# A change to a kernel

A Trainium2 kernel in raw Bass. Each change is traced through the code before it is run; then its result is given, and at the end why.

## The inputs

From the reference program:

~~~python
D_MODEL = 1024
BATCH = 1
SEQ = 1024
DEPTH = 1
CHUNK = 64
NORM_EPS = 1e-6
ROPE_THETA = 500000.0
HEAD_DIM = 64
ATT_HEADS = (D_MODEL // 2) // HEAD_DIM
ATT_KV_HEADS = ATT_HEADS // 4
Q_PER_KV = ATT_HEADS // ATT_KV_HEADS
ATT_ROT_DIM = HEAD_DIM // 4
IDX_HEADS = 8
IDX_DIM = 32
IDX_ROT_DIM = IDX_DIM // 4
TOPK_MAX = 256
Q_BLOCK = 128
ATT_WIDTH = ATT_HEADS * HEAD_DIM
MLSTM_HEAD_DIM = 128
MLSTM_HEADS = (D_MODEL // 2) // MLSTM_HEAD_DIM
MLSTM_WIDTH = MLSTM_HEADS * MLSTM_HEAD_DIM
CONV_WIDTH = 4
MIX_WIDTH = ATT_WIDTH + MLSTM_WIDTH
PROJ_SIZES = (
    ATT_WIDTH,
    ATT_KV_HEADS * HEAD_DIM,
    ATT_KV_HEADS * HEAD_DIM,
    IDX_HEADS * IDX_DIM,
    IDX_DIM,
    IDX_HEADS,
    MLSTM_WIDTH,
    MLSTM_WIDTH,
    MLSTM_WIDTH,
    MLSTM_HEADS,
    MLSTM_HEADS,
    MLSTM_WIDTH,
)
PROJ_WIDTH = sum(PROJ_SIZES)
N_EXPERTS = 32
TOP_K = 4
EXPERT_DIM = D_MODEL
SWIGLU_ALPHA = 1.702
SWIGLU_LIMIT = 7.0
EXPERT_BLOCK = 128
_drawn_inputs = setup_inputs
def setup_inputs(seed: int = 0) -> dict:
    key = jax.random.key(seed)
    ks = jax.random.split(key, 20)
    def nrm(k, shape, scale):
        return jax.random.normal(k, shape, jnp.float32) * scale
    return {
        'x': nrm(ks[0], (BATCH, SEQ, D_MODEL), 1.0),
        'mix_norm_w': 1.0 + nrm(ks[1], (DEPTH, D_MODEL), 0.02),
        'w_in': nrm(ks[2], (DEPTH, D_MODEL, PROJ_WIDTH), D_MODEL ** -0.5),
        'conv_w': nrm(ks[3], (DEPTH, CONV_WIDTH, 2 * MLSTM_WIDTH), CONV_WIDTH ** -0.5),
        'conv_b': nrm(ks[4], (DEPTH, 2 * MLSTM_WIDTH), 0.02),
        'igate_b': nrm(ks[5], (DEPTH, MLSTM_HEADS), 0.1),
        'fgate_b': 3.0 + nrm(ks[6], (DEPTH, MLSTM_HEADS), 0.5),
        'mlstm_norm_w': 1.0 + nrm(ks[7], (DEPTH, MLSTM_WIDTH), 0.02),
        'w_out': nrm(ks[8], (DEPTH, MIX_WIDTH, D_MODEL), MIX_WIDTH ** -0.5),
        'ffn_norm_w': 1.0 + nrm(ks[9], (DEPTH, D_MODEL), 0.02),
        'router_w': nrm(ks[10], (DEPTH, D_MODEL, N_EXPERTS), D_MODEL ** -0.5),
        'router_b': nrm(ks[11], (DEPTH, N_EXPERTS), 0.01),
        'w_gate_up': nrm(ks[12], (DEPTH, N_EXPERTS, D_MODEL, 2 * EXPERT_DIM), D_MODEL ** -0.5),
        'b_gate_up': nrm(ks[13], (DEPTH, N_EXPERTS, 2 * EXPERT_DIM), 0.02),
        'w_down': nrm(ks[14], (DEPTH, N_EXPERTS, EXPERT_DIM, D_MODEL), EXPERT_DIM ** -0.5),
        'b_down': nrm(ks[15], (DEPTH, N_EXPERTS, D_MODEL), 0.02),
        'final_norm_w': 1.0 + nrm(ks[16], (D_MODEL,), 0.02),
    }
def setup_inputs(seed=0):
    import zlib
    import numpy as np
    out = dict(_drawn_inputs(seed))
    spreads = {}
    factors = {'igate_b': 8.0, 'b_gate_up': 5.338, 'b_down': 6.181, 'final_norm_w': 2.856}
    for name, (base, spread) in spreads.items():
        noise = np.random.default_rng([zlib.crc32(name.encode()), seed]).standard_normal(out[name].shape)
        drawn = base * np.exp(spread * noise) if base else spread * noise
        out[name] = jnp.asarray(drawn.astype(out[name].dtype))
    for name, factor in factors.items():
        out[name] = (out[name] * factor).astype(out[name].dtype)
    return out
~~~

## The kernel

This version passes the check below. Parts that the changes do not touch are left out, as marked.

~~~python
from contextlib import ExitStack
import numpy as np
import concourse.bass as bass
from concourse import mybir
F32 = mybir.dt.float32
F32R = mybir.dt.float32r
I32 = mybir.dt.int32
U32 = mybir.dt.uint32
ALU = mybir.AluOpType
ACT = mybir.ActivationFunctionType
AX = mybir.AxisListType
P = 128
T = 1024
D = 1024
NT = T // P
KC = D // P
EPS = 1e-6
CHUNK = 64
HEADS, HD, KVH = 8, 64, 2
IH, ID = 8, 32
# ... lines 21 to 33 left out
MAIN, OVER = P, P // 4
# ... lines 35 to 51 left out
CONST = {}
def constants():
    parts, at = [], 0
# ... lines 55 to 125 left out
class Semaphores:
    def __init__(self, sem):
# ... lines 128 to 142 left out
        self.p_ht = sem("p_ht")
# ... lines 144 to 147 left out
        self.g_zero = sem("g_zero")
# ... lines 149 to 152 left out
        self.a_iqhi = sem("a_iqhi")
        self.v_iqlo = sem("v_iqlo")
        self.a_gate = sem("a_gate")
# ... lines 156 to 158 left out
        self.a_iwt = sem("a_iwt")
        self.p_is = sem("p_is")
        self.a_relu = sem("a_relu")
# ... lines 162 to 171 left out
        self.g_rq = sem("g_rq")
# ... lines 173 to 186 left out
        self.a_nd = sem("a_nd")
        self.p_in = sem("p_in")
# ... lines 189 to 201 left out
        self.p_s = sem("p_s")
        self.v_msk = sem("v_msk")
# ... lines 204 to 212 left out
        self.a_qkhi = sem("a_qkhi")
        self.p_fold = sem("p_fold")
        self.v_qklo = sem("v_qklo")
        self.a_wohi = sem("a_wohi")
        self.g_wolo = sem("g_wolo")
        self.v_wolo = sem("v_wolo")
# ... lines 219 to 275 left out
def build(nc, I, out):
    def scratch(name, shape, dt):
        return nc.dram_tensor(name, shape, dt, kind="Internal").ap()
    with ExitStack() as ctx:
# ... lines 280 to 283 left out
        def at(name, offset, shape, dt=F32):
            n = 4 * int(np.prod(shape[1:]))
            assert base + offset + n <= limit, (name, offset, n, limit - base)
            used[name] = (offset, offset + n)
            return nc.alloc_sbuf_tensor_at(name, shape, dt, offset=base + offset)
        def sem(name):
            return ctx.enter_context(nc.semaphore(name))
        KB = 1024
# ... lines 292 to 296 left out
        def const(name, p0=0, p1=None, c0=0, c1=None):
            a, rows, w = CONST[name]
            return cst[p0:rows if p1 is None else p1, a + c0:a + (w if c1 is None else c1)]
        ident = const("ident")
# ... lines 301 to 308 left out
        iwc = column(NT * IH).rearrange("p (t h) -> p t h", t=NT)
# ... lines 310 to 317 left out
        H0 = R0
        W0 = H0 + 64 * KB
        Q0 = W0 + 24 * KB
        M0 = Q0 + 24 * KB
        MVB = 4 * NT * MH * (MD + 1)
        V0 = M0 + 4 * 8 * (T + 4)
        S0 = V0 + MVB
        SCW = sum(P * (i + 1) for i in range(2, NT))
        X0 = S0 + 4 * SCW
        G0 = X0 + 12 * KB
        ht_hi = at("ht_hi", H0, [P, KC, T], F32R)
        ht_lo = at("ht_lo", H0 + 32 * KB, [P, KC, T], F32R)
        w_raw = at("w_raw", W0, [P, 2, KC, P])
        w_hi = at("w_hi", W0 + 8 * KB, [P, 2, KC, P], F32R)
        w_lo = at("w_lo", W0 + 16 * KB, [P, 2, KC, P], F32R)
        qt = at("qt", Q0, [P, 4, T])
        kt = at("kt", Q0 + 16 * KB, [P, T])
        vtok = at("vtok", Q0 + 20 * KB, [P, NT, P])
        xt = at("xt", M0, [P, XBUF, D])
        xn = at("xn", Q0, [P, XBUF, D])
        wnb = at("wnb", Q0 + 16 * KB, [P, D])
        mqk = at("mqk", M0, [P, 8, T + 4])
        rbuf = at("rbuf", M0, [P, 2, T])
        mvtok = at("mvtok", V0, [P, NT, MH, MD + 1])
        rope_i = at("rope_i", V0, [P, 2, T])
        rtmp = at("rtmp", V0 + 8 * KB, [P, T])
# ... lines 344 to 351 stand in the diff
        qtmp = at("qtmp", X0 + 8 * KB, [P, T])
        row_i = at("row_i", M0 + 24 * KB, [P, T])
        row_f = at("row_f", M0 + 28 * KB, [P, T])
        row_t = at("row_t", G0, [P, T])
        row_b = at("row_b", V0 + 12 * KB, [P, T])
        iwt = at("iwt", M0 + 8 * KB, [P, T])
        vtmp = at("vtmp", X0, [P, 2, T])
        stack = at("stack", M0 + 12 * KB, [P, T])
        mrow = at("mrow", M0 + 16 * KB, [P, T])
        carry = at("carry", M0 + 20 * KB, [P, T])
        cmul = at("cmul", X0 + 8 * KB, [P, T])
        ctmp = at("ctmp", G0 + 4 * KB, [P, T])
        mixt = at("mixt", H0, [P, KC, T])
        HW = MH * (MD + 1)
        m_kw = at("m_kw", W0 + 18 * KB, [P, 2, MH, P])
        m_sc = at("m_sc", W0 + 2 * KB, [P, MH, P])
        m_ex = at("m_ex", W0 + 4 * KB, [P, MH, P])
        m_w = at("m_w", W0 + 6 * KB, [P, MH, P])
        m_h = at("m_h", W0 + 8 * KB, [P, MH, P])
        m_hn = at("m_hn", W0 + 10 * KB, [P, MH, P])
        m_mt = at("m_mt", W0 + 12 * KB, [P, MH, P])
        m_o = at("m_o", W0 + 14 * KB, [P, 2, MH, P])
        m_in = at("m_in", H0 + 32 * KB, [P, MH, MD + 1])
        m_nd = at("m_nd", H0 + 32 * KB + 2080, [P, MH, MD + 1])
        m_up = at("m_up", H0 + 32 * KB + 4160, [P, MH, MD + 1])
        m_n = at("m_n", H0 + 32 * KB + 6240, [P, MH, MD + 1])
        state = at("state", H0 + 32 * KB + 8320, [P, MH, MD + 1])
# ... lines 379 to 393 stand in the diff
        x2 = at("x2", H0 + 56 * KB, [P, 2, D])
        h2 = at("h2", W0, [P, 2, D])
        h2t = at("h2t", W0 + 8 * KB, [P, 2, KC, P])
# ... lines 397 to 403 left out
        slots = at("slots", H0 + 92 * KB, [P, 2 + MAIN + NT])
        earlier = at("earlier", H0 + 93 * KB, [P, P], F32R)
        every = at("every", H0 + 93 * KB + 512, [P, P], F32R)
        fresh = at("fresh", H0 + 94 * KB, [P, E, NT])
        upto = at("upto", H0 + 95 * KB, [P, E, NT], F32R)
# ... lines 409 to 475 left out
        ps = ctx.enter_context(nc.psum_tensor("ps", [P, 8, 512], F32))
        def pair(b):
            return ps[:, b:b + 2, :].rearrange("p b n -> p (b n)")
# ... lines 479 to 487 left out
        ld_x, ld_w, st_mo = (s.ld_x0, s.ld_x1), (s.ld_w0, s.ld_w1), (s.st_mo0, s.st_mo1)
        fts = feature_tiles()
# ... lines 490 to 495 stand in the diff
            def nth(self, per, k):
                return self.loop * (self.a * per) + (self.b * per + k)
# ... lines 498 to 507 left out
        def _(sp):
# ... lines 509 to 531 left out
            for f in range(2, NFT):
# ... lines 533 to 535 left out
                if f == 5:
                    sp.wait_ge(s.a_relu, 48)
                    sp.wait_ge(s.p_is, 48)
                    sp.dma_start(rope_q[:], I["c_rope_q"]).then_inc(s.ld_rope, 16)
            for j in range(4):
                sp.wait_ge(s.a_ev, FT_MO + j + 1)
                sp.dma_start(mo_d[j], vtmp[:, (FT_MO + j) % 2, :]).then_inc(st_mo[j % 2], 16)
            sp.wait_ge(st_mo[0], 32)
            sp.wait_ge(st_mo[1], 32)
# ... lines 545 to 558 left out
            for t in range(NT + 1):
# ... lines 560 to 563 left out
                if t >= 1:
                    rows = slice((t - 1) * P, t * P)
                    sp.wait_ge(s.v_x2, t)
                    sp.dma_start(x2_d[rows, :], x2[:, (t - 1) % 2, :]).then_inc(st_x[(t - 1) % 2], 16)
                    sp.wait_ge(s.v_h2, t)
                    sp.dma_start(h2_d[rows, :], h2[:, (t - 1) % 2, :]).then_inc(st_h[(t - 1) % 2], 16)
            sp.dma_start(slots[:], I["c_slots"]).then_inc(s.ld_bias, 16)
            for h in range(2):
                rows = slice(E * h, E * h + E)
                sp.dma_start(braw[rows, 0:2 * D], I["b_gate_up"][0, :, :]).then_inc(s.ld_bias, 16)
                sp.dma_start(braw[rows, 2 * D:3 * D], I["b_down"][0, :, :]).then_inc(s.ld_bias, 16)
# ... lines 575 to 633 left out
        def _(gp):
            conv = Steps(gp, s.g_conv)
            def convolve(n):
# ... lines 637 to 642 left out
                elif step % 2 == 1:
# ... lines 644 to 650 left out
            for f in range(NFT):
                gp.wait_ge(s.a_whi, f + 1)
                if f >= 2:
# ... lines 654 to 663 stand in the diff
                    gp.wait_ge(s.v_score, 6 * 9)
                    gp.wait_ge(s.v_gate, 12)
                    gp.wait_ge(s.p_iwt, 1)
                    gp.wait_ge(s.p_mcol, 1)
                    nc.gpsimd.memset(mqk[:, :, 0:4], 0.0).then_inc(s.g_zero, 1)
                    gp.wait_ge(s.v_ra, 3)
                    nc.gpsimd.memset(mvtok[:, :, :, MD:MD + 1], 1.0).then_inc(s.g_zero, 1)
                if FT_Q + 2 <= f <= FT_K + 2:
                    j = f - 2 - FT_Q
                    ft = qt[:, j, :] if j < 4 else kt[:]
                    gp.wait_ge(s.ld_rope, 32)
                    gp.wait_ge(s.a_rq, j + 1)
                    nc.gpsimd.tensor_tensor(qtmp[:], qtmp[:], rope_q[:, 1, :], ALU.mult).then_inc(s.g_rq, 1)
                    nc.gpsimd.tensor_tensor(ft, ft, rope_q[:, 0, :], ALU.mult).then_inc(s.g_rq, 1)
                    gp.wait_ge(s.g_rq, 3 * j + 2)
                    nc.gpsimd.tensor_tensor(ft, ft, qtmp[:], ALU.add).then_inc(s.g_rq, 1)
                if f == FT_MQK + 2:
                    gp.wait_ge(s.g_rq, 15)
# ... lines 682 to 718 left out
            def m_state(c):
                gp.wait_ge(s.a_up, c + 1)
                gp.wait_ge(s.p_in, c + 1)
# ... lines 722 to 730 left out
            for c in range(NT + 2):
# ... lines 732 to 737 left out
                if 1 <= c <= NT:
                    m_root(c - 1)
# ... lines 740 to 748 stand in the diff
            nc.gpsimd.dma_start(x2_d[T:T + MAIN + OVER, :], I["x"][0, 0:MAIN + OVER, :]).then_inc(s.st_y, 16)
            nc.gpsimd.dma_start(h2_d[T:T + MAIN + OVER, :], I["x"][0, 0:MAIN + OVER, :]).then_inc(s.st_yo, 16)
            gp.wait_ge(s.a_wohi, KC)
            gp.wait_ge(s.v_wolo, KC // 2)
# ... lines 753 to 760 left out
            nc.gpsimd.tensor_tensor(earlier[:], const("before"), const("ones"), ALU.subtract).then_inc(s.g_bias, 1)
# ... lines 762 to 832 left out
        def _(act):
            act.wait_ge(s.g_stack, 1)
            nc.scalar.activation(rstd[:, 0:MH], mss, ACT.Sqrt, bias=EPS, scale=1.0 / D)
            def ht_hi_of(t):
                act.wait_ge(s.p_ht, t + 1)
                nc.scalar.activation(ht_hi[:, :, t * P:(t + 1) * P],
                                     pair(2 * (t % 2)).rearrange("p (c n) -> p c n", c=KC), ACT.Copy).then_inc(s.a_hthi, 1)
            def hi(f):
# ... lines 841 to 843 left out
                nc.scalar.activation(w_hi[:, f % 2, :, :], w_raw[:, f % 2, :, :], ACT.Copy).then_inc(s.a_whi, 1)
            for t in range(NT):
                act.wait_ge(ld_xt[t % XBUF], 16 * (t // XBUF + 1))
                if t >= XBUF:
                    act.wait_ge(s.p_ht, t - XBUF + 1)
# ... lines 849 to 856 left out
            def evacuate(f):
                act.wait_ge(s.p_ft, f + 1)
                src = pair(4 + 2 * (f % 2))
                if f < FT_IK:
                    nc.scalar.activation(iqt[:, f, :], src, ACT.Copy).then_inc(s.a_ev, 1)
                elif f == FT_IK:
                    nc.scalar.activation(ikt[:], src, ACT.Copy).then_inc(s.a_ev, 1)
                elif f == FT_SMALL:
                    nc.scalar.activation(iwt[0:IH, :], src[64:64 + IH, :], ACT.Copy, scale=1.0 / 16.0).then_inc(s.a_ev, 1)
                elif f < FT_K:
                    nc.scalar.activation(qt[:, f - FT_Q, :], src, ACT.Copy).then_inc(s.a_ev, 1)
                elif f == FT_K:
                    nc.scalar.activation(kt[:], src, ACT.Copy).then_inc(s.a_ev, 1)
                elif f == FT_V or FT_MV <= f < FT_MO:
                    if f == FT_V:
                        act.wait_ge(s.g_rq, 15)
                    else:
                        act.wait_ge(s.p_vt, 1 if f < FT_MV + 2 else f - FT_MV)
# ... lines 875 to 881 stand in the diff
                        act.wait_ge(s.p_vt, f - FT_MO + 4)
                    else:
                        act.wait_ge(st_mo[f % 2], 16)
# ... lines 885 to 888 left out
            def at_out(i):
                act.wait_ge(s.p_at, i + 1)
                nc.scalar.activation(mixt[:, 0:4, i * P:(i + 1) * P], ps[:, 6 + i % 2, :].rearrange("p (c n) -> p c n", n=P),
                                     ACT.Copy).then_inc(s.a_at, 1)
            def gate_step(k):
                src = pair(4 + 2 * (FT_SMALL % 2))
                if k == 0:
                    act.wait_ge(s.ld_gate, 48)
                    nc.scalar.activation(row_i[0:MH, :], src[0:MH, :], ACT.Identity, bias=igb[0:MH, :]).then_inc(s.a_gate, 1)
                elif k == 1:
                    nc.scalar.activation(row_f[0:MH, :], src[32:32 + MH, :], ACT.Identity, bias=fgb[0:MH, :]).then_inc(s.a_gate, 1)
                elif k == 2:
                    act.wait_ge(s.a_gate, 2)
                    nc.scalar.activation(row_t[0:MH, :], row_f[0:MH, :], ACT.Abs).then_inc(s.a_gate, 1)
                elif k == 3:
                    act.wait_ge(s.a_gate, 3)
                    nc.scalar.activation(row_t[0:MH, :], row_t[0:MH, :], ACT.Exp, scale=-1.0).then_inc(s.a_gate, 1)
                else:
                    act.wait_ge(s.a_gate, 4)
                    nc.scalar.activation(row_t[0:MH, :], row_t[0:MH, :], ACT.Ln, bias=1.0).then_inc(s.a_gate, 1)
            for f in range(NFT + 2):
# ... lines 910 to 914 left out
                if FT_Q + 2 <= f <= FT_K + 2:
                    j = f - 2 - FT_Q
                    act.wait_ge(s.p_rq, j + 1)
                    if j >= 1:
                        act.wait_ge(s.g_rq, 3 * j)
                    else:
                        act.wait_ge(s.a_relu, 48)
                        act.wait_ge(s.p_is, 48)
# ... lines 923 to 935 stand in the diff
                    nc.scalar.activation(ik_hi[:], ikt[:], ACT.Copy).then_inc(s.a_iqhi, 1)
                if 1 <= f <= NFT:
# ... lines 938 to 944 stand in the diff
                        if h == 2 and i + 1 < NT:
                            iq_hi_of(i + 1)
# ... lines 947 to 955 stand in the diff
                    act.wait_ge(s.p_decay, 1)
                    nc.scalar.activation(decay, ps[:, 0, 0:MH * NT].rearrange("p (h c) -> p h c", h=MH), ACT.Exp).then_inc(s.a_decay, 1)
                if f == FT_V + 2 or FT_MV + 2 <= f <= FT_MO + 1:
# ... lines 959 to 965 stand in the diff
                act.wait_ge(s.p_s1, 2 * c + 1)
                if c == 0:
# ... lines 968 to 970 left out
                for h in range(MH):
                    m = nc.scalar.activation(m_kw[:, c % 2, h, :], ps[:, 0, h * P:(h + 1) * P], ACT.Copy, scale=mexp[:, c, 1, h:h + 1])
                m.then_inc(s.a_s1, 1)
            def m_weights(c):
# ... lines 975 to 979 left out
                nc.scalar.activation(m_sc[:], ps[:, 1, :].rearrange("p (h n) -> p h n", h=MH), ACT.Copy, scale=MD ** -0.5).then_inc(s.a_s1, 1)
            def m_out(dst, bank, signal):
# ... lines 982 to 989 stand in the diff
                    act.wait_ge(s.g_st, c + 1)
                    m_out(m_up, 3, s.a_up)
                if c + 1 < NT:
                    m_keys(c + 1)
                if c >= 2:
# ... lines 995 to 997 left out
                    for h in range(MH):
                        m = nc.scalar.activation(m_mt[:, h, :], ps[:, 7, h * P:(h + 1) * P], ACT.Copy, scale=mnw[:, h:h + 1])
                    m.then_inc(s.a_mt, 1)
                if c < NT:
# ... lines 1002 to 1004 left out
                    m_out(m_nd, 3, s.a_nd)
# ... lines 1006 to 1012 left out
                if c < NT:
                    act.wait_ge(s.p_in, c + 1)
# ... lines 1015 to 1020 left out
                if 1 <= c <= NT:
                    act.wait_ge(s.g_rs, c)
                    for h in range(MH):
                        m = nc.scalar.activation(m_hn[:, h, :], m_h[:, h, :], ACT.Copy, scale=mss[:, h:h + 1])
# ... lines 1025 to 1028 left out
            def exp(u):
                i, h = u // HEADS, u % HEADS
# ... lines 1031 to 1036 left out
                nc.scalar.activation(a_p[:, u % 2, 0:w], a_s[:, u % 2, 0:w], ACT.Exp, scale=HD ** -0.5, bias=nmx[:, u % 2:u % 2 + 1],
                                     accum_out=rs[:, (i % 2) * 8 + h:(i % 2) * 8 + h + 1]).then_inc(s.a_exp, 1)
            def pt_out(u):
                i = u // HEADS
                act.wait_ge(s.p_pt, u + 1)
                if u >= 2:
                    act.wait_ge(s.p_pv, u - 1)
# ... lines 1044 to 1060 stand in the diff
                if u + 1 < NT * HEADS:
                    exp(u + 1)
                if u % HEADS == 4 and u // HEADS + 1 < NT:
                    q_hi_of(u // HEADS + 1)
                if u % HEADS == 3 and u > HEADS:
                    at_out(u // HEADS - 1)
# ... lines 1067 to 1075 left out
            def h2t_out(t):
# ... lines 1077 to 1079 left out
                nc.scalar.activation(h2t[:, t % 2, :, :], pair(4).rearrange("p (c n) -> p c n", c=KC), ACT.Copy).then_inc(s.a_h2t, 1)
            act.wait_ge(s.ld_wo, 16 * KC)
            for c in range(KC):
                nc.scalar.activation(wo_hi[:, c, :], wo_raw[c][:], ACT.Copy).then_inc(s.a_wohi, 1)
            def mx_hi_of(t):
                if t >= 2:
                    act.wait_ge(s.p_out, t - 1)
                nc.scalar.activation(mx_hi[:, t % 2, :, :], mixt[:, :, t * P:(t + 1) * P], ACT.Copy).then_inc(s.a_mxhi, 1)
            def lt_out(t):
# ... lines 1089 to 1091 left out
                nc.scalar.activation(lt[:], ps[:, 6, 0:P], ACT.Copy).then_inc(s.a_lt, 1)
# ... lines 1093 to 1106 left out
            nc.scalar.activation(bias[0:E, :], braw[0:E, :], ACT.Copy).then_inc(s.a_bias, 1)
            nc.scalar.activation(bhi[E:2 * E, :], braw[E:2 * E, :], ACT.Copy).then_inc(s.a_bias, 1)
# ... lines 1109 to 1114 left out
            def hi(u, m):
# ... lines 1116 to 1119 left out
                nc.scalar.activation(e_whi[:, m % HRING, :], e_raw[:, m % RING, :], ACT.Copy).then_inc(s.e_hi, 1)
            def x_hi(u):
                act.wait_ge(s.p_xt, u.nth(1, 2))
                nc.scalar.activation(xh[:, XNEXT[u.kind], :, :], pair(XBANK[u.kind]).rearrange("p (k n) -> p k n", k=KC),
                                     ACT.Copy).then_inc(s.e_xh, 1)
            def xo_hi(v):
                act.wait_ge(s.p_xo, v.nth(1, 1))
                nc.scalar.activation(xo[:], ps[:, 7, 0:KC * OVER].rearrange("p (k n) -> p k n", k=KC), ACT.Copy).then_inc(s.e_xoh, 1)
# ... lines 1128 to 1133 left out
            def at_hi(u, j):
                act.wait_ge(s.p_eat, u.nth(2, j + 2))
                nc.scalar.activation(ath[:, 4 * j:4 * j + 4, :], ps[:, 6, :].rearrange("p (k n) -> p k n", k=4), ACT.Copy).then_inc(s.e_ah, 1)
            def at_over(v, j):
                act.wait_ge(s.p_ao, v.nth(2, j + 2))
                nc.scalar.activation(ato[:, 4 * j:4 * j + 4, :], ps[:, 7, P * j:P * j + P].rearrange("p (k n) -> p k n", k=4),
                                     ACT.Copy).then_inc(s.e_aoh, 1)
            def y_out(u, col):
                act.wait_ge(s.p_pc, u.nth(PIECES, PIECES + RING))
                act.wait_ge(s.st_y, u.nth(16, 16))
                nc.scalar.activation(ym[:], pair(4), ACT.Copy, scale=wgate[:, bass.ds(col, 1)]).then_inc(s.e_y, 1)
            def yo_out(u, v, col):
                act.wait_ge(s.p_pc, u.nth(PIECES, PIECES + RING))
                act.wait_ge(s.st_yo, v.nth(16, 16))
                nc.scalar.activation(yo[:], ps[:, 2, 0:D // GROUPS], ACT.Copy, scale=wgo[:, bass.ds(col, 1)]).then_inc(s.e_yo, 1)
# ... lines 1149 to 1157 left out
            nc.scalar.activation(xh[:, 0, :, :], pair(2).rearrange("p (k n) -> p k n", k=KC), ACT.Copy).then_inc(s.e_xh, 1)
# ... lines 1159 to 1217 left out
        def product(dst, a_hi, a_lo, b_hi, b_lo, first, last):
            nc.tensor.matmul(dst, a_hi, b_hi, start=first, stop=False)
            nc.tensor.matmul(dst, a_hi, b_lo, start=False, stop=False)
            return nc.tensor.matmul(dst, a_lo, b_hi, start=False, stop=last)
        @block.tensor
        def _(pe):
            pe.wait_ge(s.ld_const, 16)
            for t in range(NT):
# ... lines 1226 to 1229 left out
                for c in range(KC):
                    m = nc.tensor.transpose(pair(2 * (t % 2))[:, c * P:(c + 1) * P], xn[:, t % XBUF, c * P:(c + 1) * P], ident)
                m.then_inc(s.p_ht, 1)
            def project(f, halves=(0, 1)):
# ... lines 1234 to 1241 stand in the diff
                        m = product(ps[:, 4 + 2 * (f % 2) + half, :], w_hi[:, f % 2, c, :], w_lo[:, f % 2, c, :],
                                    ht_hi[:, c, tok], ht_lo[:, c, tok], c == 0, c == KC - 1)
                if halves[-1] == 1:
                    m.then_inc(s.p_ft, 1)
            def rotate(j):
# ... lines 1247 to 1249 left out
                for half in range(2):
                    m = nc.tensor.matmul(ps[:, 2 * (j % 2) + half, :], const("swap_i"),
                                         (iqt[:, j, :] if j < 2 else ikt[:])[:, half * 512:half * 512 + 512], start=True, stop=True)
# ... lines 1253 to 1264 left out
            project(2, (1,))
            project(3, (0,))
# ... lines 1267 to 1290 stand in the diff
                    pe.wait_ge(s.a_relu, 48)
                    for c in range(NT):
                        m = nc.tensor.transpose(pair(2)[:, c * P:(c + 1) * P], stack[:, c * P:(c + 1) * P], ident)
# ... lines 1294 to 1300 left out
                if FT_Q + 1 <= f <= FT_K + 1:
# ... lines 1302 to 1308 left out
                    for half in range(2):
                        m = nc.tensor.matmul(ps[:, 2 * (j % 2) + half, :], const("swap_q"),
                                             (qt[:, j, :] if j < 4 else kt[:])[:, half * 512:half * 512 + 512], start=True, stop=True)
                    m.then_inc(s.p_rq, 1)
                if f == FT_V + 1 or FT_MV + 1 <= f <= FT_MO:
# ... lines 1314 to 1318 left out
                    for t in range(NT):
                        m = nc.tensor.transpose(pair(2 * ((j + 1) % 2))[:, t * P:(t + 1) * P],
                                                vtmp[:, (f - 1) % 2, t * P:(t + 1) * P], ident)
# ... lines 1322 to 1328 left out
            def m_keys(c):
                mt = slice(4 + c * P, 4 + (c + 1) * P)
                for h in range(MH):
                    m = nc.tensor.transpose(ps[:, 0, h * P:(h + 1) * P], mqk[:, 4 + h, mt], ident)
                m.then_inc(s.p_s1, 1)
            def m_weights(c):
                tok, mt = slice(c * P, (c + 1) * P), slice(4 + c * P, 4 + (c + 1) * P)
                for h in range(MH):
                    nc.tensor.matmul(ps[:, 1, h * P:(h + 1) * P], mqk[:, 4 + h, mt], mqk[:, h, mt], start=True, stop=True)
                for h in range(MH):
                    nc.tensor.matmul(ps[:, 2, h * P:(h + 1) * P], const("pick", c0=h * P, c1=(h + 1) * P), row_t[0:MH, tok],
# ... lines 1340 to 1345 stand in the diff
                mt = slice(4 + c * P, 4 + (c + 1) * P)
                if c < NT:
                    pe.wait_ge(s.a_s1, 2 * c + 1)
                    if c >= 1:
                        pe.wait_ge(s.a_nd, c)
                    for h in range(MH):
                        m = nc.tensor.matmul(pair_of_heads(h, 3), m_kw[:, c % 2, h, :], mvtok[:, c, h, :], start=True, stop=True)
# ... lines 1353 to 1358 stand in the diff
                        pe.wait_ge(s.a_mt, c - 2)
                    for h in range(MH):
                        m = nc.tensor.transpose(ps[:, 7, h * P:(h + 1) * P], m_hn[:, h, :], ident)
                    m.then_inc(s.p_m3, 1)
                if c < NT:
# ... lines 1364 to 1372 left out
                        m = nc.tensor.matmul(pair_of_heads(h, 5), mqk[:, h, mt], state[:, h, :], start=True, stop=True)
                    m.then_inc(s.p_in, 1)
# ... lines 1375 to 1392 stand in the diff
                    pe.wait_ge(s.a_pt, u)
                for j in range(u // HEADS + 1):
                    m = nc.tensor.transpose(pair(4)[:, j * P:(j + 1) * P], a_p[:, u % 2, j * P:(j + 1) * P], ident)
                m.then_inc(s.p_pt, 1)
            def values(u):
                i, h = u // HEADS, u % HEADS
# ... lines 1399 to 1402 left out
                for j in range(i + 1):
                    m = nc.tensor.matmul(ps[:, 6 + i % 2, h * HD:(h + 1) * HD], a_t[:, u % 2, j, :],
                                         vtok[:, j, HD * (h // 4):HD * (h // 4) + HD], start=(j == 0), stop=(j == i))
                m.then_inc(s.p_pv, 1)
            def rows_out(i):
                pe.wait_ge(s.v_arow, i + 1)
                for j in range(4):
# ... lines 1410 to 1417 stand in the diff
                if u + 2 < NT * HEADS:
                    scores(u + 2)
                if u >= 1:
                    values(u - 1)
                if u % HEADS == 3 and u > HEADS:
                    rows_out(u // HEADS - 1)
# ... lines 1424 to 1426 left out
            pe.wait_ge(s.v_wolo, KC // 2)
            def out_proj(t, half):
# ... lines 1429 to 1431 left out
                for c in range(KC):
                    cs = slice(half * 512, half * 512 + 512)
                    m = product(ps[:, 2 * (t % 2) + half, :], mx_hi[:, t % 2, c, :], mx_lo[:, t % 2, c, :],
# ... lines 1435 to 1546 left out
            def a_transposes(u, v, j):
# ... lines 1548 to 1551 left out
                if u.kind == "L":
                    pe.wait_ge(s.e_over, v.nth(8, 8 + 4 * j + 4))
                    nc.tensor.transpose(ps[:, 7, P * j:P * j + P], ao[:], ident).then_inc(s.p_ao, 1)
# ... lines 1555 to 1618 left out
        def _(dve):
            dve.wait_ge(s.ld_wn, 16)
            def ht_lo_of(t):
                dve.wait_ge(s.a_hthi, t + 1)
                lo = ht_lo[:, :, t * P:(t + 1) * P]
                nc.vector.tensor_tensor(lo, pair(2 * (t % 2)).rearrange("p (c n) -> p c n", c=KC),
                                        ht_hi[:, :, t * P:(t + 1) * P].bitcast(F32), ALU.subtract).then_inc(s.v_htlo, 1)
            for t in range(NT):
# ... lines 1627 to 1629 left out
                nc.vector.scalar_tensor_tensor(out=xn[:, t % XBUF, :], in0=xt[:, t % XBUF, :], scalar=rinv[:, t:t + 1],
                                               in1=wnb[:], op0=ALU.mult, op1=ALU.mult).then_inc(s.v_xn, 1)
                if t >= 1:
# ... lines 1633 to 1643 stand in the diff
                if j == 2:
                    iq_lo_of(2)
                ft = iqt[:, j, :] if j < 2 else ikt[:]
                dve.wait_ge(s.p_ri, j + 1)
                if j >= 1:
                    dve.wait_ge(s.v_ra, j)
                nc.vector.tensor_tensor(rtmp[:], pair(2 * (j % 2)), rope_i[:, 1, :], ALU.mult).then_inc(s.v_rm, 1)
                nc.vector.tensor_tensor(ft, ft, rope_i[:, 0, :], ALU.mult).then_inc(s.v_rc, 1)
# ... lines 1652 to 1658 stand in the diff
                sc = score[:, score_at[i]:score_at[i] + P * (i + 1)]
                for h in range(IH):
                    u = (i - 2) * IH + h
                    if h == 4 and i + 1 < NT:
                        iq_lo_of(i + 1)
                    dve.wait_ge(s.a_relu, u + 1)
                    r = rbuf[:, u % 2, 0:P * (i + 1)]
                    if h == 0:
                        nc.vector.tensor_scalar(sc, r, iwc[:, i, 0:1], None, ALU.mult).then_inc(s.v_score, 1)
                    else:
                        dve.wait_ge(s.v_score, 9 * (i - 2) + h)
                        nc.vector.scalar_tensor_tensor(out=sc, in0=r, scalar=iwc[:, i, h:h + 1], in1=sc,
# ... lines 1671 to 1675 left out
            heads = slice(0, MH)
            def chunks(a):
                return a.rearrange("p (c n) -> p c n", c=NT)
            dve.wait_ge(s.a_gate, 5)
# ... lines 1680 to 1703 left out
            nc.vector.tensor_copy(mcol, pair(2).rearrange("p (c k n) -> p c k n", c=NT, k=4)[:, :, :, 0:MH]).then_inc(s.v_mcol, 1)
# ... lines 1705 to 1721 left out
            def normalize(i):
                dve.wait_ge(s.a_exp, HEADS * (i + 1))
# ... lines 1724 to 1727 left out
                dve.wait_ge(s.p_pv, HEADS * (i + 1))
                if i >= 2:
                    dve.wait_ge(s.p_at, i - 1)
                nc.vector.tensor_tensor(arow[:, i % 2, :].rearrange("p (h n) -> p h n", h=HEADS),
                                        ps[:, 6 + i % 2, :].rearrange("p (h n) -> p h n", h=HEADS),
                                        rsi.unsqueeze(2).to_broadcast([P, HEADS, HD]), ALU.mult).then_inc(s.v_arow, 1)
# ... lines 1734 to 1744 stand in the diff
                w = P * (i + 1)
                dve.wait_ge(s.p_s, u + 1)
                if u >= 2:
                    dve.wait_ge(s.a_exp, u - 1)
                src, dst = pair(2 * (u % 2))[:, 0:w], a_s[:, u % 2, 0:w]
                if i >= 2:
                    dve.wait_ge(s.v_mask, i - 1)
                    nc.vector.tensor_tensor_reduce(dst, src, score[:, score_at[i]:score_at[i] + w], 1.0, GONE,
                                                   ALU.add, ALU.max, mx[:, u % 2:u % 2 + 1]).then_inc(s.v_msk, 1)
                else:
                    nc.vector.tensor_tensor_reduce(dst, src, seen[:, P - P * i:2 * P], 1.0, GONE,
                                                   ALU.add, ALU.max, mx[:, u % 2:u % 2 + 1]).then_inc(s.v_msk, 1)
                dve.wait_ge(s.v_msk, u + 1)
                nc.vector.tensor_scalar(nmx[:, u % 2:u % 2 + 1], mx[:, u % 2:u % 2 + 1], -HD ** -0.5, None, ALU.mult).then_inc(s.v_nm, 1)
# ... lines 1759 to 1763 left out
            def x2_of(t):
# ... lines 1765 to 1769 left out
                nc.vector.tensor_tensor(x2[:, t % 2, :], pair(2 * (t % 2)), xr[:, t % 2, :], ALU.add).then_inc(s.v_x2, 1)
# ... lines 1771 to 1784 left out
            for c in range(1, KC, 2):
                dve.wait_ge(s.a_wohi, c + 1)
                nc.vector.tensor_tensor(wo_lo[:, c, :], wo_raw[c][:], wo_hi[:, c, :].bitcast(F32), ALU.subtract).then_inc(s.v_wolo, 1)
            dve.wait_ge(s.ld_wn, 32)
            dve.wait_ge(s.ld_rw, 32)
            def mx_lo_of(t):
# ... lines 1791 to 1796 stand in the diff
            for t in range(NT):
                x2_of(t)
# ... lines 1799 to 1806 left out
            r(nc.vector.tensor_tensor(gates, best[:, :, 0:TOP], best[:, :, 0:1].to_broadcast([P, NT, TOP]), ALU.subtract))
# ... lines 1808 to 1938 left out
            for b_ in range(GROUPS):
                rows = slice(OVER * b_, OVER * b_ + OVER)
# ... lines 1941 to 1957 left out
            def lo(u, m):
# ... lines 1959 to 1961 left out
                nc.vector.tensor_tensor(e_wlo[:, m % HRING, :], e_raw[:, m % RING, :], e_whi[:, m % HRING, :].bitcast(F32),
                                        ALU.subtract).then_inc(s.e_lo, 1)
            def x_lo(u):
                dve.wait_ge(s.e_xh, u.nth(1, 2))
                b_ = XNEXT[u.kind]
                nc.vector.tensor_tensor(xl[:, b_, :, :], pair(XBANK[u.kind]).rearrange("p (k n) -> p k n", k=KC),
                                        xh[:, b_, :, :].bitcast(F32), ALU.subtract).then_inc(s.e_xl, 1)
# ... lines 1969 to 1980 left out
            def at_lo(u, j):
                dve.wait_ge(s.e_ah, u.nth(2, j + 1))
                nc.vector.tensor_tensor(atl[:, 4 * j:4 * j + 4, :], ps[:, 6, :].rearrange("p (k n) -> p k n", k=4),
                                        ath[:, 4 * j:4 * j + 4, :].bitcast(F32), ALU.subtract).then_inc(s.e_al, 1)
# ... lines 1985 to 2011 left out
            nc.vector.tensor_tensor(xl[:, 0, :, :], pair(2).rearrange("p (k n) -> p k n", k=KC), xh[:, 0, :, :].bitcast(F32),
                                    ALU.subtract).then_inc(s.e_xl, 1)
# ... lines 2014 to 2088 left out
    I = {name: nc.dram_tensor(f"in_{name}_dram", a.shape, _mybir.dt.from_np(a.dtype), kind="ExternalInput").ap()
         for name, a in held.items()}
# ... lines 2091 to 2094 left out
~~~

## The check

Each version is built for the chip and then run in the instruction-level simulator with its race detector on. The run must end, and the outputs must be finite and agree with the reference within bounds. A version can fail by a data race, a semaphore race, a deadlock, NaN or inf, wrong values, a read of memory that it has not written, or a refusal by the build. The simulator fills memory that was never written with NaN and refuses most reads of bytes that still belong to an earlier tile. The race detector takes semaphore waits and drains, with what follows from them, as order. Queue order serves between TensorE's matmuls and transposes, except in the row-tile case below; on another engine it does not order a compute instruction's write after an earlier compute instruction's read, whatever the distance. It also counts as data races, when nothing orders them, two engines on one PSUM bank and 32-partition quadrant, reads included; two matmuls from different row tiles of one tiling mode into one bank and quadrant; and two Pool instructions in which different Q7 cores both read or both write the same 16 partitions, the cores being counted from each operand's start partition. A wait on an engine's compute instruction covers its earlier compute instructions. Most reads of SBUF or PSUM bytes last written under another tensor's name are refused, padding included.

## Change 1, to the kernel above

~~~diff
--- before.py
+++ after.py
@@ -344,8 +344,8 @@
         score = at("score", S0, [P, SCW])
         iqt = at("iqt", X0, [P, 2, T])
         ikt = at("ikt", X0 + 8 * KB, [P, T])
-        iq_hi = at("iq_hi", Q0, [P, 2, IH, P], F32R)
-        iq_lo = at("iq_lo", Q0 + 8 * KB, [P, 2, IH, P], F32R)
+        iq_hi = at("iq_hi", Q0, [P, 2, 2, P], F32R)
+        iq_lo = at("iq_lo", Q0 + 8 * KB, [P, 2, 2, P], F32R)
         ik_hi = at("ik_hi", Q0 + 16 * KB, [P, T], F32R)
         ik_lo = at("ik_lo", Q0 + 20 * KB, [P, T], F32R)
         rope_q = at("rope_q", X0, [P, 2, T])
@@ -379,15 +379,15 @@
         a_s = at("a_s", H0 + 44 * KB, [P, 2, T])
         a_p = at("a_p", H0 + 52 * KB, [P, 2, T])
         a_t = at("a_t", W0, [P, 2, KC, P])
-        q_hi = at("q_hi", M0, [P, 2, HEADS, P], F32R)
-        q_lo = at("q_lo", M0 + 8 * KB, [P, 2, HEADS, P], F32R)
-        k_hi = at("k_hi", V0, [P, T], F32R)
-        k_lo = at("k_lo", V0 + 4 * KB, [P, T], F32R)
+        q_hi = at("q_hi", X0, [P, 2, 4, P], F32R)
+        q_lo = at("q_lo", X0 + 4 * KB, [P, 2, 4, P], F32R)
+        k_hi = at("k_hi", X0 + 8 * KB, [P, T], F32R)
+        k_lo = at("k_lo", G0 + 4 * KB, [P, T], F32R)
         arow = at("arow", W0 + 8 * KB, [P, 2, HEADS * HD])
         wo_hi = at("wo_hi", Q0, [P, KC, D], F32R)
         wo_lo = at("wo_lo", Q0 + 32 * KB, [P, KC, D], F32R)
         wo_raw = [at("wo_raw%d" % c, o_, [P, D]) for c, o_ in enumerate(
-            (H0 + 60 * KB, W0 + 16 * KB, W0 + 20 * KB, X0, X0 + 4 * KB, X0 + 8 * KB, G0, G0 + 4 * KB))]
+            (H0 + 60 * KB, H0 + 40 * KB, W0 + 16 * KB, W0 + 20 * KB, W0 + 12 * KB, V0 + 8064, V0 + 8064 + 4 * KB, G0))]
         mx_hi = at("mx_hi", H0 + 32 * KB, [P, 2, KC, P], F32R)
         mx_lo = at("mx_lo", H0 + 40 * KB, [P, 2, KC, P], F32R)
         xr = at("xr", H0 + 48 * KB, [P, 2, D])
@@ -490,6 +490,8 @@
         bctx = ExitStack()
         block = bctx.enter_context(nc.Block())
         w_in = I["w_in"].rearrange("o (c p) n -> p (o c) n", p=P)
+        def unit_out(u):
+            return ps[:, u % 4, :] if u < 2 * IH else pair(2 * ((u + 2) % 4))
         class Unit:
             def __init__(self, loop, a, b, kind):
                 self.loop, self.a, self.b, self.kind = loop, a, b, kind
@@ -654,10 +656,6 @@
                     gp.wait_ge(s.p_ft, f - 1)
                 nc.gpsimd.tensor_tensor(w_lo[:, f % 2, :, :], w_raw[:, f % 2, :, :],
                                         w_hi[:, f % 2, :, :].bitcast(F32), ALU.subtract).then_inc(s.g_wlo, 1)
-                if f == 1:
-                    gp.wait_ge(s.p_ht, NT)
-                    nc.gpsimd.memset(iq_hi[:].bitcast(F32), 0.0)
-                    nc.gpsimd.memset(iq_lo[:].bitcast(F32), 0.0).then_inc(s.g_zero, 1)
                 if f == 3:
                     nc.gpsimd.memset(stack[:], 0.0).then_inc(s.g_stack, 1)
                 if f == FT_MQK:
@@ -740,9 +738,6 @@
                 if c < NT:
                     m_sum(c)
                     m_state(c)
-            gp.wait_ge(s.p_in, NT)
-            nc.gpsimd.memset(q_hi[:].bitcast(F32), 0.0)
-            nc.gpsimd.memset(q_lo[:].bitcast(F32), 0.0).then_inc(s.g_zero, 1)
             for c in range(0, KC, 2):
                 gp.wait_ge(s.a_wohi, c + 1)
                 nc.gpsimd.tensor_tensor(wo_lo[:, c, :], wo_raw[c][:], wo_hi[:, c, :].bitcast(F32), ALU.subtract).then_inc(s.g_wolo, 1)
@@ -875,7 +870,7 @@
                     nc.scalar.activation(vtmp[:, f % 2, :], src, ACT.Copy).then_inc(s.a_ev, 1)
                 elif f < FT_MV:
                     if f == FT_MQK:
-                        act.wait_ge(s.g_zero, 2)
+                        act.wait_ge(s.g_zero, 1)
                     nc.scalar.activation(mqk[:, f - FT_MQK, 4:4 + T], src, ACT.Copy).then_inc(s.a_ev, 1)
                 else:
                     if f < FT_MO + 2:
@@ -923,13 +918,9 @@
                     nc.scalar.activation(qtmp[:], pair(2 * (j % 2)), ACT.Copy).then_inc(s.a_rq, 1)
                 if f == FT_SMALL + 1:
                     def iq_hi_of(i):
-                        if i == 2:
-                            act.wait_ge(s.g_zero, 1)
                         if i >= 4:
                             act.wait_ge(s.p_is, IH * (i - 3))
-                        for g in range(4):
-                            rows = slice(ID * g, ID * g + ID)
-                            nc.scalar.activation(iq_hi[rows, i % 2, g::4, :], iqt[rows, :, i * P:(i + 1) * P], ACT.Copy).then_inc(s.a_iqhi, 1)
+                        nc.scalar.activation(iq_hi[:, i % 2, :, :], iqt[:, :, i * P:(i + 1) * P], ACT.Copy).then_inc(s.a_iqhi, 1)
                     act.wait_ge(s.v_ra, 2)
                     iq_hi_of(2)
                     act.wait_ge(s.v_ra, 3)
@@ -938,7 +929,7 @@
                     evacuate(f - 1)
                 if f == FT_SMALL + 1:
                     act.wait_ge(s.p_iwt, 1)
-                    nc.scalar.activation(iwc, ps[:, 4, 0:NT * IH].rearrange("p (t h) -> p t h", t=NT), ACT.Copy).then_inc(s.a_iwt, 1)
+                    nc.scalar.activation(iwc, ps[:, 5, 0:NT * IH].rearrange("p (t h) -> p t h", t=NT), ACT.Copy).then_inc(s.a_iwt, 1)
                     for u in range(6 * IH):
                         i, h = 2 + u // IH, u % IH
                         w = P * (i + 1)
@@ -947,9 +938,9 @@
                         act.wait_ge(s.p_is, u + 1)
                         if u >= 2:
                             act.wait_ge(s.v_score, 9 * ((u - 2) // IH) + (u - 2) % IH + 1)
-                        nc.scalar.activation(rbuf[:, u % 2, 0:w], pair(2 * (u % 2))[:, 0:w], ACT.Relu).then_inc(s.a_relu, 1)
-                        if u >= 22 and (u - 22) % 4 == 0 and (u - 22) // 4 < 5:
-                            gate_step((u - 22) // 4)
+                        nc.scalar.activation(rbuf[:, u % 2, 0:w], unit_out(u)[:, 0:w], ACT.Relu).then_inc(s.a_relu, 1)
+                        if u in (3, 6, 9, 12, 15):
+                            gate_step(u // 3 - 1)
                 if f == FT_SMALL + 2:
                     act.wait_ge(s.v_mcol, 1)
                     nc.scalar.activation(mexp, mcol[:, :, 1:4, :], ACT.Exp).then_inc(s.a_mexp, 1)
@@ -959,7 +950,7 @@
                     j = 0 if f == FT_V + 2 else f - 1 - FT_MV
                     act.wait_ge(s.p_vt, j + 1)
                     if j == 1:
-                        act.wait_ge(s.g_zero, 3)
+                        act.wait_ge(s.g_zero, 2)
                     dst = vtok[:] if j == 0 else mvtok[:, :, j - 1, 0:MD]
                     nc.scalar.activation(dst, pair(2 * ((j + 1) % 2)).rearrange("p (t n) -> p t n", t=NT), ACT.Copy).then_inc(s.a_vt, 1)
             def m_keys(c):
@@ -982,8 +973,18 @@
                 for k in range(2):
                     m = nc.scalar.activation(dst[:, 2 * k:2 * k + 2, :], ps[:, bank + k, 0:2 * (MD + 1)].rearrange("p (h n) -> p h n", h=2), ACT.Copy)
                 m.then_inc(signal, 1)
+            def q_hi_of(i):
+                if i >= 2:
+                    act.wait_ge(s.p_s, HEADS * (i - 1))
+                nc.scalar.activation(q_hi[:, i % 2, :, :], qt[:, :, i * P:(i + 1) * P], ACT.Copy).then_inc(s.a_qkhi, 1)
             m_keys(0)
             for c in range(NT + 2):
+                if c == NT:
+                    act.wait_ge(s.g_rq, 15)
+                    act.wait_ge(st_mo[0], 32)
+                    act.wait_ge(st_mo[1], 32)
+                    nc.scalar.activation(k_hi[:], kt[:], ACT.Copy).then_inc(s.a_qkhi, 1)
+                    q_hi_of(0)
                 if c < NT:
                     m_weights(c)
                     act.wait_ge(s.p_up, c + 1)
@@ -1044,17 +1045,6 @@
                 nc.scalar.activation(a_t[:, u % 2, 0:i + 1, :], pair(4)[:, 0:P * (i + 1)].rearrange("p (c n) -> p c n", n=P),
                                      ACT.Copy).then_inc(s.a_pt, 1)
             act.wait_ge(s.g_mix, NT)
-            act.wait_ge(s.g_rq, 15)
-            nc.scalar.activation(k_hi[:], kt[:], ACT.Copy).then_inc(s.a_qkhi, 1)
-            def q_hi_of(i):
-                if i == 0:
-                    act.wait_ge(s.g_zero, 4)
-                if i >= 2:
-                    act.wait_ge(s.p_s, HEADS * (i - 1))
-                for g in range(KVH):
-                    rows = slice(HD * g, HD * g + HD)
-                    nc.scalar.activation(q_hi[rows, i % 2, 4 * g:4 * g + 4, :], qt[rows, :, i * P:(i + 1) * P], ACT.Copy).then_inc(s.a_qkhi, 1)
-            q_hi_of(0)
             exp(0)
             for u in range(NT * HEADS):
                 pt_out(u)
@@ -1234,8 +1224,8 @@
                 pe.wait_ge(s.g_wlo, f + 1)
                 if f >= 2:
                     pe.wait_ge(s.a_ev, f - 1)
-                if f == 5:
-                    pe.wait_ge(s.a_gate, 2)
+                if f in (4, 5):
+                    pe.wait_ge(s.a_relu, 6 * IH - 7 + f)
                 for half in halves:
                     tok = slice(half * 512, half * 512 + 512)
                     for c in range(KC):
@@ -1267,24 +1257,30 @@
             rotate(2)
             project(3, (1,))
             pe.wait_ge(s.v_rm, 3)
-            for u in range(6 * IH):
+            for u in range(0, 6 * IH, 2):
                 i, h = 2 + u // IH, u % IH
                 w = P * (i + 1)
                 if u == 2:
                     pe.wait_ge(s.a_ev, 4)
                     for t in range(NT):
-                        m = nc.tensor.transpose(ps[:, 4, t * IH:(t + 1) * IH], iwt[0:IH, t * P:(t + 1) * P], ident[0:IH, 0:IH])
+                        m = nc.tensor.transpose(ps[:, 5, t * IH:(t + 1) * IH], iwt[0:IH, t * P:(t + 1) * P], ident[0:IH, 0:IH])
                     m.then_inc(s.p_iwt, 1)
-                if u >= 2:
-                    pe.wait_ge(s.a_relu, u - 1)
+                if u == 2 * IH:
+                    pe.wait_ge(s.a_iwt, 1)
+                    pe.wait_ge(s.a_gate, 2)
+                elif u >= 4:
+                    pe.wait_ge(s.a_relu, u - 2)
                 if h == 0:
-                    pe.wait_ge(s.v_iqlo, 4 * (i - 1) + 1)
+                    pe.wait_ge(s.v_iqlo, i)
                 for a in range(0, w, 512):
                     b = min(a + 512, w)
-                    m = product(pair(2 * (u % 2))[:, a:b], iq_hi[:, i % 2, h, :], iq_lo[:, i % 2, h, :], ik_hi[:, a:b], ik_lo[:, a:b],
-                                True, True)
-                m.then_inc(s.p_is, 1)
-            pe.wait_ge(s.a_iwt, 1)
+                    for n, (q_, k_) in enumerate(((iq_hi, ik_hi), (iq_hi, ik_lo), (iq_lo, ik_hi))):
+                        for e in range(2):
+                            rows = slice(ID * ((h + e) % 4), ID * ((h + e) % 4) + ID)
+                            m = nc.tensor.matmul(unit_out(u + e)[:, a:b], q_[rows, i % 2, (h + e) // 4, :], k_[rows, a:b],
+                                                 start=(n == 0), stop=(n == 2))
+                            if n == 2 and b == w:
+                                m.then_inc(s.p_is, 1)
             for f in range(4, NFT + 1):
                 if f == 5:
                     pe.wait_ge(s.v_gate, 12)
@@ -1340,6 +1336,19 @@
                                      start=True, stop=False)
                     m = nc.tensor.matmul(ps[:, 2, h * P:(h + 1) * P], ident, const("future"), start=False, stop=True)
                 m.then_inc(s.p_s1, 1)
+            def scores(u):
+                i, h = u // HEADS, u % HEADS
+                w = P * (i + 1)
+                if u >= 2:
+                    pe.wait_ge(s.v_msk, u - 1)
+                if h == 0:
+                    pe.wait_ge(s.v_qklo, i + 2)
+                rows = slice(HD * (h // 4), HD * (h // 4) + HD)
+                for a in range(0, w, 512):
+                    b = min(a + 512, w)
+                    m = product(pair(2 * (u % 2))[:, a:b], q_hi[rows, i % 2, h % 4, :], q_lo[rows, i % 2, h % 4, :],
+                                k_hi[rows, a:b], k_lo[rows, a:b], True, True)
+                m.then_inc(s.p_s, 1)
             m_keys(0)
             m_weights(0)
             for c in range(NT + 2):
@@ -1353,6 +1362,10 @@
                     m.then_inc(s.p_up, 1)
                 if c + 1 < NT:
                     m_keys(c + 1)
+                if c == NT + 1:
+                    pe.wait_ge(s.a_nd, NT)
+                    scores(0)
+                    scores(1)
                 if c >= 2:
                     pe.wait_ge(s.a_hn, c - 1)
                     if c >= 3:
@@ -1375,18 +1388,6 @@
                 if c + 1 < NT:
                     pe.wait_ge(s.a_s1, 2 * c + 2)
                     m_weights(c + 1)
-            def scores(u):
-                i, h = u // HEADS, u % HEADS
-                w = P * (i + 1)
-                if u >= 2:
-                    pe.wait_ge(s.v_msk, u - 1)
-                if h == 0:
-                    pe.wait_ge(s.v_qklo, 2 * (i + 1) + 1)
-                for a in range(0, w, 512):
-                    b = min(a + 512, w)
-                    m = product(pair(2 * (u % 2))[:, a:b], q_hi[:, i % 2, h, :], q_lo[:, i % 2, h, :], k_hi[:, a:b], k_lo[:, a:b],
-                                True, True)
-                m.then_inc(s.p_s, 1)
             def transposes(u):
                 pe.wait_ge(s.a_exp, u + 1)
                 if u >= 1:
@@ -1410,8 +1411,6 @@
                     m = nc.tensor.transpose(ps[:, 6 + i % 2, j * P:(j + 1) * P], arow[:, i % 2, j * P:(j + 1) * P], ident)
                 m.then_inc(s.p_at, 1)
             pe.wait_ge(s.a_mt, NT)
-            scores(0)
-            scores(1)
             for u in range(NT * HEADS + 1):
                 if u < NT * HEADS:
                     transposes(u)
@@ -1633,11 +1632,9 @@
                     ht_lo_of(t - 1)
             ht_lo_of(NT - 1)
             def iq_lo_of(i):
-                for g in range(4):
-                    rows = slice(ID * g, ID * g + ID)
-                    dve.wait_ge(s.a_iqhi, 4 * (i - 2) + g + (1 if i == 2 else 2))
-                    nc.vector.tensor_tensor(iq_lo[rows, i % 2, g::4, :], iqt[rows, :, i * P:(i + 1) * P],
-                                            iq_hi[rows, i % 2, g::4, :].bitcast(F32), ALU.subtract).then_inc(s.v_iqlo, 1)
+                dve.wait_ge(s.a_iqhi, 1 if i == 2 else i)
+                nc.vector.tensor_tensor(iq_lo[:, i % 2, :, :], iqt[:, :, i * P:(i + 1) * P],
+                                        iq_hi[:, i % 2, :, :].bitcast(F32), ALU.subtract).then_inc(s.v_iqlo, 1)
             dve.wait_ge(s.ld_const, 16)
             dve.wait_ge(s.ld_rope, 16)
             for j in range(3):
@@ -1652,7 +1649,7 @@
                 dve.wait_ge(s.v_rm, j + 1)
                 dve.wait_ge(s.v_rc, j + 1)
                 nc.vector.tensor_tensor(ft, ft, rtmp[:], ALU.add).then_inc(s.v_ra, 1)
-            dve.wait_ge(s.a_iqhi, 5)
+            dve.wait_ge(s.a_iqhi, 2)
             nc.vector.tensor_tensor(ik_lo[:], ikt[:], ik_hi[:].bitcast(F32), ALU.subtract).then_inc(s.v_iqlo, 1)
             dve.wait_ge(s.a_iwt, 1)
             for i in range(2, NT):
@@ -1734,11 +1731,9 @@
             dve.wait_ge(s.a_qkhi, 1)
             nc.vector.tensor_tensor(k_lo[:], kt[:], k_hi[:].bitcast(F32), ALU.subtract).then_inc(s.v_qklo, 1)
             def q_lo_of(i):
-                for g in range(KVH):
-                    rows = slice(HD * g, HD * g + HD)
-                    dve.wait_ge(s.a_qkhi, 2 * i + g + 2)
-                    nc.vector.tensor_tensor(q_lo[rows, i % 2, 4 * g:4 * g + 4, :], qt[rows, :, i * P:(i + 1) * P],
-                                            q_hi[rows, i % 2, 4 * g:4 * g + 4, :].bitcast(F32), ALU.subtract).then_inc(s.v_qklo, 1)
+                dve.wait_ge(s.a_qkhi, i + 2)
+                nc.vector.tensor_tensor(q_lo[:, i % 2, :, :], qt[:, :, i * P:(i + 1) * P],
+                                        q_hi[:, i % 2, :, :].bitcast(F32), ALU.subtract).then_inc(s.v_qklo, 1)
             q_lo_of(0)
             for u in range(NT * HEADS):
                 i, h = u // HEADS, u % HEADS
@@ -1791,6 +1786,7 @@
                 dve.wait_ge(s.a_mxhi, t + 1)
                 nc.vector.tensor_tensor(mx_lo[:, t % 2, :, :], mixt[:, :, t * P:(t + 1) * P], mx_hi[:, t % 2, :, :].bitcast(F32),
                                         ALU.subtract).then_inc(s.v_mxlo, 1)
+            dve.wait_ge(s.v_wolo, KC // 2)
             mx_lo_of(0)
             mx_lo_of(1)
             nc.vector.tensor_reduce(fold[:], ident.rearrange("p (j e) -> p e j", e=E), AX.X, ALU.add).then_inc(s.v_lg, 1)
~~~

### Trace

1. Hunks, in order.
- `iq_hi`/`iq_lo` shrink to [P,2,2,P]. `q_hi`, `q_lo`, `k_hi` move to X0, X0+4K, X0+8K, and `k_lo` to G0+4K. Six of the eight `wo_raw` slots change place.
- `unit_out` gives bank u%4 for u<16, else the pair at 2*((u+2)%4).
- The Pool memsets of iq and q go, with the waits on `p_ht` and `p_in`; the `g_zero` thresholds become 1 and 2.
- ACT: `iq_hi_of` is one copy, `iwc` reads bank 5, gate steps run at u=3..15, and `k_hi`/`q_hi_of(0)` move to c==NT.
- PE: index units go in pairs on row tiles of 32. `scores` uses row tiles of 64, and its units 0 and 1 move to c==NT+1.
- DVE: the `a_iqhi`/`a_qkhi` counts change, and a `v_wolo` wait is added.

2. Do the smaller operands hold the right heads? The old code wrote `iq_hi[rows, i % 2, g::4, :]` from `iqt[rows, :, ...]`, so head g+4t sits in rows 32g, tile t. The new read uses rows `ID*((h+e)%4)` and tile `(h+e)//4`, which is the same place. The keys are `k_[rows]`; formerly the zero rows masked the others. For q, old heads 4g..4g+3 came from rows 64g, tiles 0..3; the new indices are `h // 4` and `h % 4`. The zeros are no longer needed, and every slice read is written whole by `q_hi_of`, `q_lo_of`, `iq_hi_of` or `iq_lo_of`. The mathematics is unchanged.

3. Row tiles and banks for the index units. u=0 and 1 take rows 0 and 32 in banks 0 and 1; u=2 and 3 take rows 64 and 96 in banks 2 and 3. Because IH=8, u%4 equals h%4, so for u<16 a bank always sees one row tile. w is 384 or 512 there, which fits one bank. At u=16, w=640: rows 0 use banks 4,5 and u=17 rows 32 use 6,7; u=18 rows 64 use banks 0,1 and u=19 rows 96 use 2,3. Banks 0 to 3 last held units 12 to 15 from partly different row tiles. The Trainium skill's PSUM page says that different row tiles may not be in one bank together. At u=18 the wait is `a_relu >= 16`, so those units are finished and read. Later reuse is four units apart on the same tile, with `a_relu >= u-2`. The two groups that are open together lie in different banks. Row starts 0/32/64/96 are the legal ones in the skill's TensorE page.

4. Banks 4 to 7 at u=16. The iwt transposes write bank 5 after `a_ev >= 4`, and `iwc` reads it; PE waits `a_iwt 1`. Gate steps 0 and 1 read pair(6) at u=3 and u=6; PE waits `a_gate 2`. Both ACT events need only units up to 6, so PE at 16 can be released. Is `project(4)` safe? It writes banks 4,5, last used by u=44, and waits 48-7+4=45. `project(5)` writes 6,7, last used by u=45, and waits 46. The stack transposes wait 48, which also covers banks 0 to 3.

5. Signals for `p_is`: each unit increments once, at n==2 with b==w. For w=1024 only the second piece has b==w. Order is u then u+1; the skill's TensorE page says that matmuls complete in program order, so ACT's `p_is >= u+1` names the right unit.

6. iq counts. `a_iqhi` is 1 for i=2, 2 for ik, 3 for i=3, up to 7. DVE waits 1, 2, then i. `v_iqlo` is 1, 2 (ik), 3 and so on; PE waits i, so i=2 needs 2, which includes `ik_lo`. Slot reuse at i=4: ACT waits `p_is 8`, all units of i=2, and DVE follows through `a_iqhi 4`. Could it lock? ACT asks for i=4 at u=10, when p_is has passed 8; PE needs it only at u=16. No cycle appears.

7. Removed Pool waits. `p_ht NT` had kept iq writes off `xn` at Q0. ACT writes `iq_hi` after `evacuate(2)`, hence after p_ft 3, which follows all transposes. The Pool's `memset(stack[:])` over xt at f==3 stands behind `p_ft 2`, and the two projected halves together need all tokens. `g_zero` now counts mqk 1 and mvtok 2, matching ACT's waits 1 and 2. `evacuate` into `qt` follows the whole relu loop, so iq is dead by then.

8. Is X0 free at c==NT? `vtmp` (X0..8K) is read by the mo stores; ACT waits `st_mo` 32 on both semaphores, two stores each. PE's transposes of `vtmp` were followed by ACT's `p_vt` waits. `qtmp` and `rope_q` are covered by `g_rq 15`. `cmul` and `ctmp` belong to the convolution, whose results chunks 0 to 7 have consumed by then; the convolution's own lines are left out. `k_lo` at G0+4K misses `row_t` at G0..4K.

9. `scores(0)`, `scores(1)` at c=9 write banks 0 and 2. `a_nd 8` depends on the last keys, weights and exponents, so banks 0 to 2 have been read. PE waits `v_qklo 2`: DVE's `k_lo` and `q_lo_of(0)`, which need `a_qkhi` 1 and 2 from ACT at the head of c=8. ACT's c=8 then needs `p_m3 7`, made by PE at c=8, before the scores. ACT's c=9 needs `p_m3 8`, which PE issues after them. No printed DVE wait before `k_lo` needs PE's c=9 work. DVE then writes `a_s` at H0+44K; `state` ends at H0+32K+10384, about 42.2K, so no overlap.

10. Later scores: u=4 is row tile 64 in banks 0,1 where u=2 used row tile 0. PE waits `v_msk 3`, so unit 2 has been read. `v_qklo i+2` matches k, q0, q1. `q_hi_of(2)` waits `p_s 8`.

11. `wo_raw`. wo_lo spans Q0+32K to Q0+64K. M0 is Q0+24K and V0 = M0+32896, so wo_lo ends at V0+8064, exactly where slot 5 begins; slot 6 ends at V0+16256, below S0 = V0+16512. Slot 4 (W0+12K..16K) lies after `arow`. Slot 1 (H0+40K) overlaps `state` and the tail of `m_n`, dead after the mLSTM. The load waits are left out, but old slot 1 at W0+16K already overlapped `m_o`'s second half, so a wait past the last chunk had to precede it. `mx_lo` at H0+40K overwrites slot 1: DVE's `a_wohi` waits cover ACT's read and the new `v_wolo` wait covers its own. Pool's `wo_lo` starts after `a_wohi`, hence after attention.

12. Weighing: no failure stands in the printed lines. The riskiest new access is the row-tiled unit 18 in bank 0, closed by `pe.wait_ge(s.a_relu, u - 2)`. The early write of `k_hi` and `q_hi` over X0 comes next, closed by the `g_rq` and `st_mo` waits. What remains is the unprinted load and convolution lines. The forecast is a pass.

Verdict before the run: it passes the check (chance of passing: 81 in 100).

### Result

The version passed the check. It also gave the right result on a Trainium2 chip.

## Why change 1 passed

A near version failed with a data race:

~~~text
RaceCondition: Single-core race (core 0)
WRITE(wo_lo_110) without proper synchronization with prior op READ(wo_raw5_116) which is Activation instruction #549, but this WRITE is only synchronized with Activation instructions through #544.
Prior Instruction I-2836 : ACT Activation out=[dt.float32r@wo_hi_109_set+5120:[[8192, 128], [1, 1024]]] in=[dt.float32@wo_raw5_116_set:[[1024, 128], [1, 1024]], 0, 1, 0] func=ActivationFunctionType.Copy  update:S[a_wohi]++1
[cut]
~~~

From that version to this one:

~~~diff
--- before.py
+++ after.py
@@ -388,5 +388,5 @@
         wo_lo = at("wo_lo", Q0 + 32 * KB, [P, KC, D], F32R)
         wo_raw = [at("wo_raw%d" % c, o_, [P, D]) for c, o_ in enumerate(
-            (H0 + 60 * KB, W0 + 16 * KB, W0 + 20 * KB, M0, M0 + 4 * KB, M0 + 8 * KB, M0 + 12 * KB, M0 + 16 * KB))]
+            (H0 + 60 * KB, H0 + 40 * KB, W0 + 16 * KB, W0 + 20 * KB, W0 + 12 * KB, V0 + 8064, V0 + 8064 + 4 * KB, G0))]
         mx_hi = at("mx_hi", H0 + 32 * KB, [P, 2, KC, P], F32R)
         mx_lo = at("mx_lo", H0 + 40 * KB, [P, 2, KC, P], F32R)
@@ -1787,4 +1787,5 @@
                 nc.vector.tensor_tensor(mx_lo[:, t % 2, :, :], mixt[:, :, t * P:(t + 1) * P], mx_hi[:, t % 2, :, :].bitcast(F32),
                                         ALU.subtract).then_inc(s.v_mxlo, 1)
+            dve.wait_ge(s.v_wolo, KC // 2)
             mx_lo_of(0)
             mx_lo_of(1)
~~~

The place that the near version broke is the staging of the raw output weights. Attention now keeps `q_hi`, `q_lo`, `k_hi` and `k_lo` in X0 and at G0+4K, so `wo_raw` had to move.

The near version put slots 3 to 7 at M0 to M0+20K. `wo_lo` starts at Q0+32K, which is M0+8K, and holds 32K. Slot 5 at M0+8K was therefore exactly chunk 0 of `wo_lo`. The message names READ(wo_raw5), ACT #549, writing `wo_hi` at +5120, which is c=5; c=0 is then #544. A write ordered only through #544 fits `gp.wait_ge(s.a_wohi, c + 1)` at c=0, and of `wo_lo` only chunk 0, which Pool writes, lies on slot 5: the write could destroy slot 5 before it was copied. Order by semaphore waits and drains, with what follows from them, not lateness, is what the detector counts between these two engines; the check states that rule.

Here slots 5 and 6 begin at `V0 + 8064`. V0 is M0+32896, so that is M0+40960, the byte where `wo_lo` ends; they stop at V0+16256, before S0 = V0+16512.

Slot 1, moved to H0+40K, now lies under `mx_lo`. DVE reads slot 1 and later writes `mx_lo`; queue order does not cover that, by the check's rule. `dve.wait_ge(s.v_wolo, KC // 2)` does. Dropping that wait was not run.

The trace in hindsight. Step 11 decided it: it recomputed the end of `wo_lo` and named the new `v_wolo` wait.

False steps:
- Step 1, "Six of the eight": seven entries change; only slot 0 stays.
- Step 9, "about 42.2K": 32K+10384 bytes is 42.14K; the conclusion stands.
- Step 10, "banks 0,1" for u=4: w is 128 there, so bank 0 alone.

Step 8 on the convolution, step 9 on the `p_m3` waits and step 11 on the load wait rested on left-out lines. The simulator pass settles these for the detector; the chip run shows right values only.

To carry over. When staging buffers are moved into a region that a later result partly fills, add up both ranges in bytes and check that each overlapping write waits for the last read of the old contents, including reads on the writing engine.
